# A change to a kernel

A Trainium2 kernel in Tile for eight cores. Each change is traced through the code before it is run; then its result is given, and at the end why.

## The reference

~~~python
import jax, jax.numpy as jnp
from jax import lax
import numpy as np
D_MODEL = 1024
BATCH = 1
SEQ = 512
DEPTH = 1
CHUNK = 64
N_MEM = 256
HEAD_DIM = 64
FOX_HEADS = 8
CHUNK_HEADS = 8
FOX_WIDTH = FOX_HEADS * HEAD_DIM
CHUNK_WIDTH = CHUNK_HEADS * HEAD_DIM
IN_COLS = 3 * FOX_WIDTH + FOX_HEADS + 3 * CHUNK_WIDTH
Q_BLOCK = 128
LEFT_CHUNKS = 8
REL_CLIP = 128
NUM_REL = CHUNK + REL_CLIP
MEM_HEADS = 4
MEM_HEAD_DIM = D_MODEL // MEM_HEADS
D_FF = -(-8 * D_MODEL // 768) * 256
EPS = 1e-6
NEG_INF = -1e30
kernel_name = "hybrid_fox_chunkrel_memxattn_block"
def rms_norm(x, g):
    xf = x.astype(jnp.float32)
    y = xf * lax.rsqrt(jnp.mean(xf * xf, axis=-1, keepdims=True) + EPS)
    return (y * g.astype(jnp.float32)).astype(x.dtype)
def fox_attention(q, k, v, log_f):
    B, S, H, D = q.shape
    nb = S // Q_BLOCK
    scale = D ** -0.5
    c = lax.cumsum(log_f, axis=1)
    c_keys = jnp.transpose(c, (0, 2, 1))
    k_pos = jnp.arange(S)
    q_blocks = jnp.transpose(q.reshape(B, nb, Q_BLOCK, H, D), (1, 0, 2, 3, 4))
    c_blocks = jnp.transpose(c.reshape(B, nb, Q_BLOCK, H), (1, 0, 3, 2))
    def one_block(args):
        i, q_i, c_i = args
        q_pos = i * Q_BLOCK + jnp.arange(Q_BLOCK)
        s = jnp.einsum('bqhd,bkhd->bhqk', q_i, k).astype(jnp.float32) * scale
        s = s + c_i[..., :, None] - c_keys[:, :, None, :]
        s = jnp.where((k_pos[None, :] <= q_pos[:, None])[None, None], s, NEG_INF)
        p = jax.nn.softmax(s, axis=-1)
        return jnp.einsum('bhqk,bkhd->bqhd', p.astype(v.dtype), v)
    out = lax.map(one_block, (jnp.arange(nb), q_blocks, c_blocks))
    return jnp.transpose(out, (1, 0, 2, 3, 4)).reshape(B, S, H, D)
def chunked_rel_attention(q, k, v, rel_bias):
    B, S, H, D = q.shape
    nc = S // CHUNK
    band = (LEFT_CHUNKS + 1) * CHUNK
    pad = LEFT_CHUNKS * CHUNK
    scale = D ** -0.5
    kp = jnp.pad(k, ((0, 0), (pad, 0), (0, 0), (0, 0)))
    vp = jnp.pad(v, ((0, 0), (pad, 0), (0, 0), (0, 0)))
    idx = (jnp.arange(nc) * CHUNK)[:, None] + jnp.arange(band)[None, :]
    k_band = kp[:, idx]
    v_band = vp[:, idx]
    q_c = q.reshape(B, nc, CHUNK, H, D)
    s = jnp.einsum('bnqhd,bnkhd->bhnqk', q_c, k_band).astype(jnp.float32) * scale
    dist = jnp.arange(CHUNK)[:, None] + pad - jnp.arange(band)[None, :]
    rel_idx = jnp.clip(dist, -(CHUNK - 1), REL_CLIP) + (CHUNK - 1)
    bias = rel_bias.astype(jnp.float32)[:, rel_idx]
    s = s + bias[None, :, None]
    valid = (idx - pad) >= 0
    s = jnp.where(valid[None, None, :, None, :], s, NEG_INF)
    p = jax.nn.softmax(s, axis=-1)
    o = jnp.einsum('bhnqk,bnkhd->bnqhd', p.astype(v.dtype), v_band)
    return o.reshape(B, S, H, D)
def memory_cross_attention(h, m, w_q, w_kv, w_o):
    B, S, _ = h.shape
    q = (h @ w_q).reshape(B, S, MEM_HEADS, MEM_HEAD_DIM)
    k, v = jnp.split(m @ w_kv, 2, axis=-1)
    k = k.reshape(B, N_MEM, MEM_HEADS, MEM_HEAD_DIM)
    v = v.reshape(B, N_MEM, MEM_HEADS, MEM_HEAD_DIM)
    s = jnp.einsum('bshd,bmhd->bhsm', q, k).astype(jnp.float32) * (MEM_HEAD_DIM ** -0.5)
    p = jax.nn.softmax(s, axis=-1)
    o = jnp.einsum('bhsm,bmhd->bshd', p.astype(v.dtype), v).reshape(B, S, D_MODEL)
    return o @ w_o
def swiglu(h, w_gate_up, w_down):
    g, u = jnp.split(h @ w_gate_up, 2, axis=-1)
    return (jax.nn.silu(g) * u) @ w_down
def setup_float32(seed: int = 0) -> dict:
    key = jax.random.key(0)
    ks = jax.random.split(key, 24)
    def nrm(k, shape, scale):
        return scale * jax.random.normal(k, shape, jnp.float32)
    def gain(k, n):
        return 1.0 + nrm(k, (DEPTH, n), 0.05)
    s_d = D_MODEL ** -0.5
    w_in = jnp.concatenate([
        nrm(ks[0], (DEPTH, D_MODEL, 3 * FOX_WIDTH), s_d),
        nrm(ks[1], (DEPTH, D_MODEL, FOX_HEADS), 0.1 * s_d),
        nrm(ks[2], (DEPTH, D_MODEL, 3 * CHUNK_WIDTH), s_d),
    ], axis=-1)
    b_fgate = jnp.linspace(3.0, 7.0, FOX_HEADS)[None, :] + nrm(ks[3], (DEPTH, FOX_HEADS), 0.3)
    return {
        "x": jax.random.normal(ks[4], (BATCH, SEQ, D_MODEL), jnp.float32),
        "mem": jax.random.normal(ks[5], (BATCH, N_MEM, D_MODEL), jnp.float32),
        "g_mix_pre": gain(ks[6], D_MODEL),
        "w_in": w_in,
        "b_fgate": b_fgate,
        "rel_bias": nrm(ks[7], (DEPTH, CHUNK_HEADS, NUM_REL), 0.5),
        "g_fox_out": gain(ks[8], FOX_WIDTH),
        "g_chunk_out": gain(ks[9], CHUNK_WIDTH),
        "w_out": nrm(ks[10], (DEPTH, D_MODEL, D_MODEL), s_d),
        "g_mix_post": gain(ks[11], D_MODEL),
        "g_mem_pre": gain(ks[12], D_MODEL),
        "g_mem_kv": gain(ks[13], D_MODEL),
        "w_mem_q": nrm(ks[14], (DEPTH, D_MODEL, D_MODEL), s_d),
        "w_mem_kv": nrm(ks[15], (DEPTH, D_MODEL, 2 * D_MODEL), s_d),
        "w_mem_o": nrm(ks[16], (DEPTH, D_MODEL, D_MODEL), s_d),
        "g_mem_post": gain(ks[17], D_MODEL),
        "g_ffn_pre": gain(ks[18], D_MODEL),
        "w_gate_up": nrm(ks[19], (DEPTH, D_MODEL, 2 * D_FF), s_d),
        "w_down": nrm(ks[20], (DEPTH, D_FF, D_MODEL), D_FF ** -0.5),
        "g_ffn_post": gain(ks[21], D_MODEL),
    }
def reference_float32(x, mem, g_mix_pre, w_in, b_fgate, rel_bias, g_fox_out, g_chunk_out, w_out,
              g_mix_post, g_mem_pre, g_mem_kv, w_mem_q, w_mem_kv, w_mem_o, g_mem_post,
              g_ffn_pre, w_gate_up, w_down, g_ffn_post):
    B, S, _ = x.shape
    splits = [FOX_WIDTH, 2 * FOX_WIDTH, 3 * FOX_WIDTH, 3 * FOX_WIDTH + FOX_HEADS,
              3 * FOX_WIDTH + FOX_HEADS + CHUNK_WIDTH, 3 * FOX_WIDTH + FOX_HEADS + 2 * CHUNK_WIDTH]
    for l in range(DEPTH):
        h = rms_norm(x, g_mix_pre[l])
        proj = h @ w_in[l]
        q_f, k_f, v_f, f_logit, q_c, k_c, v_c = jnp.split(proj, splits, axis=-1)
        log_f = jax.nn.log_sigmoid((f_logit + b_fgate[l]).astype(jnp.float32))
        o_f = fox_attention(q_f.reshape(B, S, FOX_HEADS, HEAD_DIM),
                            k_f.reshape(B, S, FOX_HEADS, HEAD_DIM),
                            v_f.reshape(B, S, FOX_HEADS, HEAD_DIM), log_f)
        o_c = chunked_rel_attention(q_c.reshape(B, S, CHUNK_HEADS, HEAD_DIM),
                                    k_c.reshape(B, S, CHUNK_HEADS, HEAD_DIM),
                                    v_c.reshape(B, S, CHUNK_HEADS, HEAD_DIM), rel_bias[l])
        o_f = rms_norm(o_f.reshape(B, S, FOX_WIDTH), g_fox_out[l])
        o_c = rms_norm(o_c.reshape(B, S, CHUNK_WIDTH), g_chunk_out[l])
        mix = jnp.concatenate([o_f, o_c], axis=-1) @ w_out[l]
        x = x + rms_norm(mix, g_mix_post[l])
        h = rms_norm(x, g_mem_pre[l])
        m = rms_norm(mem, g_mem_kv[l])
        ca = memory_cross_attention(h, m, w_mem_q[l], w_mem_kv[l], w_mem_o[l])
        x = x + rms_norm(ca, g_mem_post[l])
        h = rms_norm(x, g_ffn_pre[l])
        x = x + rms_norm(swiglu(h, w_gate_up[l], w_down[l]), g_ffn_post[l])
    return x
_drawn_inputs = setup_float32
def setup_float32(seed=0):
    import zlib
    import numpy as np
    out = dict(_drawn_inputs(seed))
    spreads = {}
    factors = {}
    for name, (base, spread) in spreads.items():
        noise = np.random.default_rng([zlib.crc32(name.encode()), seed]).standard_normal(out[name].shape)
        drawn = base * np.exp(spread * noise) if base else spread * noise
        out[name] = __import__('jax').numpy.asarray(drawn.astype(out[name].dtype))
    for name, factor in factors.items():
        out[name] = (out[name] * factor).astype(out[name].dtype)
    return out
def setup_inputs():
    return {k: jnp.asarray(v).astype(jnp.bfloat16) for k, v in setup_float32(0).items()}
def reference(**inputs):
    out = reference_float32(**{k: v.astype(jnp.float32) for k, v in inputs.items()})
    return jax.tree.map(lambda v: v.astype(jnp.bfloat16), out)
~~~

## The kernel

This version passes the check below. Parts that the changes do not touch are left out, as marked.

~~~python
import concourse.bass as bass
from concourse import mybir
BF = mybir.dt.bfloat16
F32 = mybir.dt.float32
ACT = mybir.ActivationFunctionType
OP = mybir.AluOpType
AX = mybir.AxisListType
NEG = -1e30
EPS = 1e-6
GROUPS = [list(range(8))]
SYNC = mybir.DependencyInfo(mybir.DependencyClass.Sync, mybir.DependencyReason.DATA)
def input_shard_spec():
# ... lines 13 to 15 left out
        "w_mem_o": (None, ("core_a", "core_b"), None),
    }
def kernel(tc, ins, outs):
    nc = tc.nc
    out = outs[0]
# ... lines 21 to 27 stand in the diff
        tc.manual_schedule(),
        tc.tile_pool(name="w", bufs=1) as wp,
        tc.tile_pool(name="rot", bufs=2) as rp,
        tc.tile_pool(name="att", bufs=4) as tp8,
        tc.tile_pool(name="dram", bufs=1, space=bass.MemoryType.DRAM) as dp,
        tc.tile_pool(name="psS", bufs=4, space=bass.MemoryType.PSUM) as pS,
        tc.tile_pool(name="psM", bufs=3, space=bass.MemoryType.PSUM) as pM,
        tc.tile_pool(name="psW", bufs=1, space=bass.MemoryType.PSUM) as pW,
    ):
        pools = {"S": pS, "M": pM, "W": pW}
        def ps(tag="M", shape=(128, 512), dt=F32):
            return pools[tag].tile(list(shape), dt, tag="ps" + tag, name="ps" + tag)
        ecm = tc.tile_pool(name="early", bufs=1)
        ep = ecm.__enter__()
        ident = wp.tile([128, 128], BF, name="ident")
        V.memset(ident[:], 0.0)
# ... lines 44 to 46 left out
        ones = wp.tile([128, 512], BF, name="ones")
        V.memset(ones[:], 1.0)
# ... lines 49 to 54 left out
        onesf = wp.tile([128, 128], F32, name="onesf")
        V.memset(onesf[:], 1.0)
        epsb = {}
        for n in (512, 1024):
            epsb[n] = wp.tile([128, 1], F32, name=f"eps{n}")
            V.memset(epsb[n][:], n * EPS)
        pair = wp.tile([128, 128], F32, name="pair")
        V.memset(pair[:], 0.0)
        mfl = wp.tile([128, 256], F32, name="mfl")
        V.memset(mfl[:], 0.0)
        nlf = wp.tile([128, 8, 2], F32, name="nlf")
# ... lines 66 to 75 stand in the diff
        S.dma_start(out=grow[0:8, :], in_=ins["g_mix_pre"][0].rearrange("(k p) -> k p", p=128))
        fkd = dp.tile([1, 2], BF, name="fkd")
# ... lines 78 to 87 stand in the diff
            P.dma_start(out=t[:], in_=x[i * 128:(i + 1) * 128, :])
            xt.append(t)
        win = ins["w_in"][0].rearrange("(k p) c -> p k c", p=128)
        cb = pid * 128 + (pid // 4) * 1032
        wf = wp.tile([128, 8, 2], BF, name="wf")
# ... lines 93 to 95 left out
        P.dma_start(out=wf[:], in_=win[:, :, bass.ds((pid % 4) * 2 + 1536, 2)])
        P.dma_start(out=wqm[:], in_=win[:, :, bass.ds(cb, 128)])
        P.dma_start(out=wkm[:], in_=win[:, :, bass.ds(cb + 512, 128)])
        P.dma_start(out=wv[:], in_=win[:, :, bass.ds(cb + 1024, 128)])
# ... lines 100 to 107 left out
        P.dma_start(out=wk[:], in_=wkv[:, :, bass.ds(hd * 256, 256)])
        P.dma_start(out=wq[:], in_=ins["w_mem_q"][0].rearrange("(k p) c -> p k c", p=128))
        P.dma_start(out=wvm[:], in_=wkv[:, :, bass.ds(hd * 256 + 1024, 256)])
        P.dma_start(out=wo[:], in_=ins["w_mem_o"][0].rearrange("(k p) c -> p k c", p=128))
        xown = ep.tile([64, 1024], BF, name="xown")
        P.dma_start(out=xown[:], in_=x[bass.ds(pid * 64, 64), :])
        wout = wp.tile([128, 8, 1024], BF, name="wout")
        wor = ins["w_out"][0].rearrange("(k p) c -> p k c", p=128)
# ... lines 116 to 128 stand in the diff
        G.dma_start(out=bfb[:], in_=ins["b_fgate"][0:1, bass.ds(h0, 2)].to_broadcast([128, 2]))
        flagb = wp.tile([128, 1], BF, name="flagb")
        G.dma_start(out=flagb[:], in_=fkd[0:1, bass.ds(gpid // 4, 1)].to_broadcast([128, 1]))
        hank = wp.tile([128, 2, 256], BF, name="hank")
        ea = extd[:]
        G.dma_start(out=hank[:], in_=bass.AP(tensor=ea.tensor, offset=ea.offset, ap=[[1, 128], [384, 2], [1, 256]]))
        gnames = ["g_mix_post", "g_mem_pre", "g_mem_kv", "g_mem_post", "g_ffn_pre"]
        for n, nm in enumerate(gnames):
            G.dma_start(out=grow[8 * n + 8:8 * n + 16, :], in_=ins[nm][0].rearrange("(k p) -> k p", p=128))
        G.dma_start(out=grow[48:52, :], in_=ins["g_fox_out"][0].rearrange("(k p) -> k p", p=128))
        G.dma_start(out=grow[52:56, :], in_=ins["g_chunk_out"][0].rearrange("(k p) -> k p", p=128))
        gprow = wp.tile([1, 1024], BF, name="gprow")
        G.dma_start(out=gprow[:], in_=ins["g_ffn_post"][:, :])
        for b in (0, 64, -64):
            G.affine_select(out=pair[:], in_=pair[:], compare_op=OP.not_equal, fill=1.0, base=b,
                            pattern=[[-1, 128]], channel_multiplier=1)
        def warm(dep, n):
            w = ps("W")
            for _ in range(n):
                T.matmul(w[:, :], lhsT=dep, rhs=ones[:], start=True, stop=True)
        def isqrt(o, i, n):
            S.activation(out=o, in_=i, func=ACT.Ln, bias=epsb[n][:])
            return S.activation(out=o, in_=o, func=ACT.Exp, scale=-0.5)
        warm(ones[:, 0:128], 6)
        gT = wp.tile([128, 56], F32, name="gT")
        gmix, gpo, gmp, gkv, gmpo, gfpre, goc = [gT[:, 8 * n:8 * n + 8] for n in range(7)]
        gps = ps("M", (128, 1024), BF)
        T.transpose(gps[:, 0:8], grow[0:8, :], ident[0:8, 0:8])
        V.tensor_scalar(out=gmix, in0=gps[:, 0:8], scalar1=32.0, scalar2=None, op0=OP.mult)
        hT = ep.tile([128, 8, 512], BF, name="hT")
        ss = wp.tile([128, 4], F32, name="ss")
        rx = wp.tile([128, 4], F32, name="rx")
        for i in range(4):
            junk = rp.tile([128, 1024], BF, name="junk")
            S.activation(out=junk[:], in_=xt[i][:], func=ACT.Square, accum_out=ss[:, i:i + 1])
            t = ps("S", (128, 1024), BF)
            for k in range(8):
                T.transpose(t[:, k * 128:k * 128 + 128], xt[i][:, k * 128:k * 128 + 128], ident[:])
            warm(xt[i][:, 0:128], 1)
            V.tensor_tensor(out=hT[:, :, i * 128:i * 128 + 128], in0=t[:].rearrange("p (a b) -> p a b", a=8),
                            in1=gmix.unsqueeze(2).to_broadcast([128, 8, 128]), op=OP.mult)
        isqrt(rx[:], ss[:], 1024)
        fps = ps("M")
        for i in range(4):
            for k in range(8):
# ... lines 174 to 184 stand in the diff
        V.tensor_copy(flag[:], flagb[:])
        bff = wp.tile([128, 2], F32, name="bff")
        V.tensor_copy(bff[:], bfb[:])
        z = wp.tile([128, 4, 2], F32, name="z")
        V.tensor_tensor(out=z[:], in0=fl[:], in1=bff[:].unsqueeze(1).to_broadcast([128, 4, 2]), op=OP.add)
        az = wp.tile([128, 4, 2], F32, name="az")
        V.scalar_tensor_tensor(out=az[:], in0=z[:], scalar=-1.0, in1=z[:], op0=OP.mult, op1=OP.max)
        lz = wp.tile([128, 4, 2], F32, name="lz")
        S.activation(out=lz[:], in_=az[:], func=ACT.Exp, scale=-1.0)
        S.activation(out=lz[:], in_=lz[:], func=ACT.Ln, bias=onesf[:, 0:1])
        V.scalar_tensor_tensor(out=nlf[:, 4:8, :], in0=z[:], scalar=0.0, in1=lz[:], op0=OP.min, op1=OP.subtract)
        V.tensor_scalar(out=nlf[:, 4:8, :], in0=nlf[:, 4:8, :], scalar1=flag[:], scalar2=-1.0, op0=OP.mult, op1=OP.mult)
        qT = wp.tile([128, 512], BF, name="qT")
        kT = wp.tile([128, 512], BF, name="kT")
        qp, kp = ps("S"), ps("S")
        for k in range(8):
            T.matmul(qp[:], lhsT=wqm[:, k, :], rhs=hT[:, k, :], start=(k == 0), stop=(k == 7))
        V.scalar_tensor_tensor(out=qT[:], in0=qp[:], scalar=0.125, in1=rbc[:], op0=OP.mult, op1=OP.mult)
        cps = ps("M")
        for j in range(4):
            T.matmul(cps[:, 0:8], lhsT=(triu if j == 0 else onesf)[:], rhs=nlf[:, 4 - j:8 - j, :], start=(j == 0), stop=(j == 3))
        c3 = cps[:, 0:8].rearrange("p (a b) -> p a b", a=4)
        for h in range(2):
            V.tensor_copy(hl[:, :, 32 * h:32 * h + 1], c3[:, :, h:h + 1])
            V.tensor_tensor(out=hl[:, :, 32 * h + 1:32 * h + 2], in0=c3[:, :, h:h + 1], in1=hl[:, :, 32 * h:32 * h + 1], op=OP.subtract)
        nflag = wp.tile([128, 1], F32, name="nflag")
        V.tensor_scalar(out=nflag[:], in0=flag[:], scalar1=-1.0, scalar2=1.0, op0=OP.mult, op1=OP.add)
        V.tensor_scalar(out=mfl[:, 0:128], in0=mk[:], scalar1=flag[:], scalar2=None, op0=OP.mult)
        V.tensor_tensor(out=hank[:], in0=hank[:], in1=farb[:].to_broadcast([128, 2, 256]), op=OP.subtract)
        for k in range(4):
            T.matmul(kp[:], lhsT=wkm[:, k, :], rhs=hT[:, k, :], start=(k == 0), stop=False)
        rps = ps("M")
# ... lines 217 to 220 left out
        bps = ps("M")
# ... lines 222 to 225 left out
        for h in range(2):
            V.scalar_tensor_tensor(out=biasT[:, h, :], in0=bps[:, h * 256:h * 256 + 256], scalar=nflag[:], in1=mfl[:], op0=OP.mult, op1=OP.add)
        V.memset(biasT[64:128, :, 0:64], NEG)
        V.tensor_tensor(out=kT[:], in0=kp[:], in1=rbc[:], op=OP.mult)
        vv = wp.tile([128, 4, 128], BF, name="vv")
        def vproj(i):
            t = ps("M")
            for k in range(8):
                T.matmul(t[:, 0:128], lhsT=hT[:, k, i * 128:i * 128 + 128], rhs=wv[:, k, :], start=(k == 0), stop=(k == 7))
            S.activation(out=vv[:, i, :], in_=t[:, 0:128], func=ACT.Copy, scale=rx[:, i:i + 1])
        oT = wp.tile([128, 512], BF, name="oT")
        pes, dgs, pts = {}, {}, {}
        def scores(i):
            q0, w = i * 128, (i + 1) * 128
            sp = [ps("S"), ps("S")]
            for h in range(2):
                T.matmul(sp[h][:, 0:w], lhsT=ones[32 * h:32 * h + 2, 0:128], rhs=crow[32 * h:32 * h + 2, 0:w], start=True, stop=True)
            for h in range(2):
                if i > 0:
                    T.matmul(sp[h][:, q0 - 128:q0], lhsT=biasT[:, h, 128:256], rhs=ident[:], start=False, stop=True, skip_group_check=True)
                T.matmul(sp[h][:, q0:w], lhsT=biasT[:, h, 0:128], rhs=ident[:], start=False, stop=True, skip_group_check=True)
            for h in range(2):
                hp = slice(64 * h, 64 * h + 64)
                T.matmul(sp[h][:, 0:w], lhsT=qT[hp, q0:w], rhs=kT[hp, 0:w], start=False, stop=True, skip_group_check=True)
            nm = tp8.tile([128, 2], F32, name="nm")
            zs = tp8.tile([128, 2], F32, name="zs")
# ... lines 252 to 274 stand in the diff
                    S.copy(pt[h][:, 0:w], t[:, 0:w])
            pts[i] = pt
        def pv(i):
            q0, w = i * 128, (i + 1) * 128
            o = ps("M")
            for j in range(i + 1):
                for h in range(2):
                    T.matmul(o[64 * h:64 * h + 64, 0:128], lhsT=vv[:, j, 64 * h:64 * h + 64], rhs=pts[i][h][:, j * 128:j * 128 + 128], start=(j == 0), stop=(j == i))
# ... lines 283 to 289 left out
        am = wp.tile([128, 8, 128], BF, name="am")
        gm16 = wp.tile([128, 8], F32, name="gm16")
        bm = wp.tile([128, 1024], BF, name="bm")
        def mem_stats():
            gps2 = ps("W", (128, 1024), BF)
            T.transpose(gps2[:, 0:56], grow[0:56, :], ident[0:56, 0:56])
            V.tensor_scalar(out=gT[:, 8:48], in0=gps2[:, 8:48], scalar1=32.0, scalar2=None, op0=OP.mult)
            V.tensor_scalar(out=goc, in0=gps2[:, 48:56], scalar1=float(512 ** 0.5), scalar2=None, op0=OP.mult)
            V.tensor_scalar(out=gm16[:], in0=gmp, scalar1=1.0 / 16, scalar2=None, op0=OP.mult)
            mj = rp.tile([128, 1024], BF, name="junk")
            S.activation(out=mj[:], in_=mem[:], func=ACT.Square, accum_out=mss[:])
            isqrt(mr[:], mss[:], 1024)
            V.tensor_scalar(out=mdg[:], in0=ident[:], scalar1=mr[:], scalar2=None, op0=OP.mult)
        def mem_t(b):
            t = ps("M")
            for k in range(4):
                kt = b * 4 + k
                T.matmul(t[:, k * 128:k * 128 + 128], lhsT=mem[:, kt * 128:kt * 128 + 128], rhs=mdg[:], start=True, stop=True)
            V.tensor_tensor(out=mT[:, b * 4:b * 4 + 4, :], in0=t[:].rearrange("p (a b) -> p a b", a=4),
                            in1=gkv[:, b * 4:b * 4 + 4].unsqueeze(2).to_broadcast([128, 4, 128]), op=OP.mult)
        def mem_wq(d):
            t = ps("M", (128, 1024), BF)
            for k in range(8):
                T.transpose(t[:, k * 128:k * 128 + 128], wq[:, k, d * 128:d * 128 + 128], ident[:])
            if d == 0:
                S.copy(wqT[:, d, :], t[:])
            else:
                V.tensor_copy(wqT[:, d, :], t[:])
        def mem_kv(s):
            t = ps("M")
            for d in range(2):
                for k in range(8):
                    T.matmul(t[:, d * 128:d * 128 + 128], lhsT=(wk, wvm)[s][:, k, d * 128:d * 128 + 128], rhs=mT[:, k, :], start=(k == 0), stop=(k == 7))
            S.copy(kvT[:, 2 * s:2 * s + 2, :].rearrange("p a b -> p (a b)"), t[:, 0:256])
        def mem_a(b):
            t = ps("M")
            for k in range(4):
                kt = b * 4 + k
                for d in range(2):
                    T.matmul(t[:, k * 128:k * 128 + 128], lhsT=wqT[:, d, kt * 128:kt * 128 + 128], rhs=kvT[:, d, :], start=(d == 0), stop=(d == 1))
            V.tensor_tensor(out=am[:, b * 4:b * 4 + 4, :], in0=t[:].rearrange("p (a b) -> p a b", a=4),
                            in1=gm16[:, b * 4:b * 4 + 4].unsqueeze(2).to_broadcast([128, 4, 128]), op=OP.mult)
        def mem_b(n):
            t = ps("M")
# ... lines 334 to 381 stand in the diff
        xTo = wp.tile([128, 512], BF, name="xTo")
        V.tensor_copy(xTo[:], t[:, 0:512])
        gpp = ps("M")
        for h in range(2):
            T.matmul(gpp[64 * h:64 * h + 64, :], lhsT=ones[0:1, 0:64], rhs=gprow[:, 512 * h:512 * h + 512], start=True, stop=True)
        gpost = wp.tile([128, 512], BF, name="gpost")
        S.activation(out=gpost[:], in_=gpp[:], func=ACT.Copy, scale=32.0)
        ecm.__exit__(None, None, None)
        lcm = tc.tile_pool(name="late", bufs=1, reuse_waits="tile")
        lp = lcm.__enter__()
        wg = lp.tile([128, 8, 352], BF, name="wg")
        wu = lp.tile([128, 8, 352], BF, name="wu")
        wd = lp.tile([128, 3, 1024], BF, name="wd")
        wdr = ins["w_down"][0]
        hold = P.dma_start(out=wg[:], in_=wgu[:, :, bass.ds(pid * 352, 352)])
        after(hold, bcopy)
        P.dma_start(out=wu[:], in_=wgu[:, :, bass.ds(pid * 352 + 2816, 352)])
        P.dma_start(out=wd[:, 0:2, :], in_=wdr[bass.ds(pid * 352, 256), :].rearrange("(k p) c -> p k c", p=128))
        P.dma_start(out=wd[0:96, 2, :], in_=wdr[bass.ds(pid * 352 + 256, 96), :])
        def r8(ap):
            return ap.rearrange("p (a b) -> p a b", a=8)
        def gb(g):
            return g.unsqueeze(2).to_broadcast([128, 8, 64])
        def rstd(src_sq, name):
            t = ps("M")
            for k in range(8):
                T.matmul(t[:, 0:64], lhsT=ones[:, 0:128], rhs=src_sq[:, k * 64:k * 64 + 64], start=(k == 0), stop=(k == 7))
            r = wp.tile([128, 64], F32, name=name)
            isqrt(r[:], t[:, 0:64], 1024)
            return r
        def rbb(r):
# ... lines 413 to 421 stand in the diff
        warm(osq[:, 0:128], 5)
        ro = wp.tile([128, 128], F32, name="ro")
        isqrt(ro[:], t[:, 0:128], 512)
        onr = rp.tile([128, 512], BF, name="tmpb")
        for b in range(2):
            V.tensor_tensor(out=onr[:, b * 256:b * 256 + 256].rearrange("p (a b) -> p a b", a=4), in0=og[:, b * 256:b * 256 + 256].rearrange("p (a b) -> p a b", a=4),
                            in1=ro[:, b * 64:b * 64 + 64].unsqueeze(1).to_broadcast([128, 4, 64]), op=OP.mult)
        def proj64(w, rhs):
            t = ps("S")
            for c in range(8):
                for k in range(8):
                    T.matmul(t[:, c * 64:c * 64 + 64], lhsT=w[:, k, c * 128:c * 128 + 128], rhs=rhs(k), start=(k == 0), stop=(k == 7))
            return t
        mix = proj64(wout, lambda k: onr[:, k * 64:k * 64 + 64])
        def post(y, g, res, name):
            sq = wp.tile([128, 512], BF, name="post_sq")
            S.activation(out=sq[:], in_=y[:], func=ACT.Square)
# ... lines 439 to 451 stand in the diff
        for k in range(8):
            for h in range(2):
                T.matmul(sc[64 * h:64 * h + 64, :], lhsT=x1[:, k * 64:k * 64 + 64],
                         rhs=aall[:, 4 * h:4 * h + 4, k, :], start=(k == 0), stop=(k == 7))
        r2p = ps("M")
        for k in range(8):
            for h in range(2):
                T.matmul(r2p[64 * h:64 * h + 64, 0:1], lhsT=x1q[:, k * 64:k * 64 + 64], rhs=ones[:, 0:1], start=(k == 0), stop=(k == 7))
# ... lines 460 to 464 left out
        pe = rp.tile([128, 512], BF, name="tmpa")
        pn = rp.tile([128, 512], BF, name="tmpb")
        rzz = wp.tile([128, 2], F32, name="rzz")
        for a in range(2):
            cs = slice(a * 256, a * 256 + 256)
            V.tensor_reduce(out=mx[:, a:a + 1], in_=sc[:, cs], axis=AX.X, op=OP.max, negate=True)
            V.tensor_scalar(out=nb[:, a:a + 1], in0=mx[:, a:a + 1], scalar1=r2[:], scalar2=None, op0=OP.mult)
        for a in range(2):
            cs = slice(a * 256, a * 256 + 256)
            S.activation(out=pe[:, cs], in_=sc[:, cs], func=ACT.Exp, scale=r2[:], bias=nb[:, a:a + 1], accum_out=zz[:, a:a + 1])
            V.reciprocal(out=rzz[:, a:a + 1], in_=zz[:, a:a + 1])
            V.tensor_scalar(out=pn[:, cs], in0=pe[:, cs], scalar1=rzz[:, a:a + 1], scalar2=None, op0=OP.mult)
        warm(x1q[:, 0:128], 7)
        ptp = ps("M", (128, 1024), BF)
        for b in range(4):
            T.transpose(ptp[:, b * 128:b * 128 + 128], pn[:, b * 128:b * 128 + 128], ident[:])
# ... lines 481 to 503 stand in the diff
                T.transpose(xb[64 * h:64 * h + 64, k * 128:k * 128 + 128], x2[:, (h * 4 + k) * 64:(h * 4 + k) * 64 + 64], ident[:])
# ... lines 505 to 556 stand in the diff
        V.scalar_tensor_tensor(out=fin[:], in0=yg[:], scalar=yr[:], in1=x2r[:], op0=OP.mult, op1=OP.add)
        fall = lp.tile([128, 8, 512], BF, name="fall")
        with tc.collective(replica_groups=GROUPS, shared_outs=[fall[:]], sems=1) as cc:
            (sem,) = cc.sems
            inc = cc.remote_dma_broadcast_einops(fall[:], fin[:], remote_sem=sem, repeat="R p f -> S p R f")
            cc.wait_inc(sem, inc, acquire=[fall[:]])
# ... lines 563 to 566 left out
~~~

## The check

Each version is built for the chip and then run in the instruction-level simulator with its race detector on. The run must end, and the outputs must be finite and agree with the reference within bounds. A version can fail by a data race, a semaphore race, a deadlock, NaN or inf, wrong values, a read of memory that it has not written, or a refusal by the build. The simulator fills memory that was never written with NaN and refuses most reads of bytes that still belong to an earlier tile. Tile gives a tile its slot at its first write; tiles of one tag take their slots in the order in which the code first writes them, while other ready work may be reordered; a deadlock over slots is found when the kernel is built.

## Change 1, to the kernel above

~~~diff
--- before.py
+++ after.py
@@ -21,7 +21,6 @@
     V, S, T, P, G = nc.vector, nc.scalar, nc.tensor, nc.sync, nc.gpsimd
     pid = nc.sync.partition_id()
     gpid = nc.gpsimd.partition_id()
-    apid = nc.scalar.partition_id()
     def after(dma, inst):
         tc.add_manual_dep(dma.ins, inst.ins.name, SYNC, reason="hold a bulk load back")
     with (
@@ -66,10 +65,8 @@
         V.memset(nlf[:, 0:4, :], 0.0)
         hl = wp.tile([128, 4, 34], BF, name="hl")
         V.memset(hl[:], 0.0)
-        identf = wp.tile([128, 128], F32, name="identf")
         G.affine_select(out=ident[:], in_=ident[:], compare_op=OP.not_equal, fill=1.0, base=0,
                         pattern=[[-1, 128]], channel_multiplier=1)
-        V.tensor_copy(identf[:], ident[:])
         x = ins["x"][0]
         xt = []
         grow = wp.tile([64, 128], BF, name="grow")
@@ -78,10 +75,6 @@
         S.dma_start(out=fkd[:], in_=fk[:])
         rb = ins["rel_bias"][0]
         extd = dp.tile([2, 384], BF, name="extd")
-        ah = (apid % 4) * 2
-        S.dma_start(out=extd[:, 64:256], in_=rb[bass.ds(ah, 2), :])
-        S.dma_start(out=extd[:, 0:64], in_=rb[bass.ds(ah, 2), 0:64])
-        S.dma_start(out=extd[:, 256:384].unsqueeze(2), in_=rb[bass.ds(ah, 2), 191:192].unsqueeze(1).to_broadcast([2, 128, 1]))
         S.preload_act_table_set("natural_log_exp_and_others")
         for i in range(4):
             t = ep.tile([128, 1024], BF, name=f"x{i}")
@@ -116,13 +109,16 @@
         for k in range(0, 8, 2):
             P.dma_start(out=wout[:, k:k + 2, :], in_=wor[:, k:k + 2, :])
         wgu = ins["w_gate_up"][0].rearrange("(k p) c -> p k c", p=128)
+        h0 = (gpid % 4) * 2
+        G.dma_start(out=extd[:, 64:256], in_=rb[bass.ds(h0, 2), :])
+        G.dma_start(out=extd[:, 0:64], in_=rb[bass.ds(h0, 2), 0:64])
+        G.dma_start(out=extd[:, 256:384].unsqueeze(2), in_=rb[bass.ds(h0, 2), 191:192].unsqueeze(1).to_broadcast([2, 128, 1]))
         G.affine_select(out=triu[:], in_=triu[:], compare_op=OP.is_ge, fill=0.0, base=0,
                         pattern=[[1, 128]], channel_multiplier=-1)
         G.affine_select(out=mk[:], in_=mk[:], compare_op=OP.is_ge, fill=NEG, base=0,
                         pattern=[[1, 128]], channel_multiplier=-1)
         G.affine_select(out=jrev[:], in_=jrev[:], compare_op=OP.not_equal, fill=1.0, base=-127,
                         pattern=[[1, 128]], channel_multiplier=1)
-        h0 = (gpid % 4) * 2
         farb = wp.tile([128, 2, 1], BF, name="farb")
         G.dma_start(out=farb[:], in_=rb[bass.ds(h0, 2), 191:192].unsqueeze(0).to_broadcast([128, 2, 1]))
         bfb = wp.tile([128, 2], BF, name="bfb")
@@ -174,11 +170,19 @@
                 T.matmul(fps[:, 2 * i:2 * i + 2], lhsT=hT[:, k, i * 128:i * 128 + 128], rhs=wf[:, k, :], start=(k == 0), stop=(k == 7))
         fl = wp.tile([128, 4, 2], F32, name="fl")
         V.tensor_tensor(out=fl[:], in0=fps[:, 0:8].rearrange("p (a b) -> p a b", a=4), in1=rx[:].unsqueeze(2).to_broadcast([128, 4, 2]), op=OP.mult)
+        rhl = wp.tile([128, 2, 4], BF, name="rhl")
+        V.tensor_copy(rhl[:, 0, :], rx[:])
+        V.tensor_tensor(out=rhl[:, 1, :], in0=rx[:], in1=rhl[:, 0, :], op=OP.subtract)
+        rhf = wp.tile([128, 2, 4], F32, name="rhf")
+        V.tensor_copy(rhf[:], rhl[:])
         rbp = ps("M")
+        dgr = wp.tile([128, 2, 4, 128], BF, name="dgr")
         for i in range(4):
-            dgf = rp.tile([128, 128], F32, name="dgf")
-            V.tensor_scalar(out=dgf[:], in0=identf[:], scalar1=rx[:, i:i + 1], scalar2=None, op0=OP.mult)
-            T.matmul(rbp[:, i * 128:i * 128 + 128], lhsT=onesf[:], rhs=dgf[:], start=True, stop=True)
+            for b in range(2):
+                V.tensor_scalar(out=dgr[:, b, i, :], in0=ident[:], scalar1=rhf[:, b, i:i + 1], scalar2=None, op0=OP.mult)
+        warm(hT[:, 0, 384:512], 2)
+        for b in range(2):
+            T.matmul(rbp[:], lhsT=ones[:, 0:128], rhs=dgr[:, b, :, :].rearrange("p a b -> p (a b)"), start=(b == 0), stop=(b == 1))
         rbc = wp.tile([128, 512], F32, name="rbc")
         S.copy(rbc[:], rbp[:])
         flag = wp.tile([128, 1], F32, name="flag")
@@ -252,23 +256,24 @@
             pe = [tp8.tile([128, 512], BF, name=f"pe{h}") for h in range(2)]
             for h in range(2):
                 V.tensor_reduce(out=nm[:, h:h + 1], in_=sp[h][:, 0:w], axis=AX.X, op=OP.max, negate=True)
-            for h in range(2):
                 S.activation(out=pe[h][:, 0:w], in_=sp[h][:, 0:w], func=ACT.Exp, bias=nm[:, h:h + 1], accum_out=zs[:, h:h + 1])
             pes[i] = (pe, zs)
-        def flip(i):
-            w = (i + 1) * 128
+        def diags(i):
             pe, zs = pes[i]
             rz = tp8.tile([128, 2], F32, name="rz")
             dg = tp8.tile([128, 2, 128], BF, name="dg")
+            for h in range(2):
+                V.reciprocal(out=rz[:, h:h + 1], in_=zs[:, h:h + 1])
+                G.tensor_scalar(out=dg[:, h, :], in0=ident[:], scalar1=rz[:, h:h + 1], scalar2=None, op0=OP.mult)
+            dgs[i] = dg
+        def flip(i):
+            w = (i + 1) * 128
             pt = [tp8.tile([128, 512], BF, name=f"pt{h}") for h in range(2)]
-            for h in range(2):
-                V.reciprocal(out=rz[:, h:h + 1], in_=zs[:, h:h + 1])
-                V.tensor_scalar(out=dg[:, h, :], in0=ident[:], scalar1=rz[:, h:h + 1], scalar2=None, op0=OP.mult)
             for h in range(2):
                 t = ps("M")
                 for j in range(i + 1):
                     cs = slice(j * 128, j * 128 + 128)
-                    T.matmul(t[:, cs], lhsT=pe[h][:, cs], rhs=dg[:, h, :], start=True, stop=True)
+                    T.matmul(t[:, cs], lhsT=pes[i][0][h][:, cs], rhs=dgs[i][:, h, :], start=True, stop=True)
                 if h == 0:
                     V.tensor_copy(pt[h][:, 0:w], t[:, 0:w])
                 else:
@@ -334,48 +339,49 @@
             for d in range(2):
                 T.matmul(t[:], lhsT=kvT[:, 2 + d, :], rhs=wo[:, d, n * 512:n * 512 + 512], start=(d == 0), stop=(d == 1))
             return S.copy(bm[:, n * 512:n * 512 + 512], t[:])
+        mem_stats()
         scores(3)
+        scores(2)
         vproj(0)
         vproj(1)
-        scores(2)
+        diags(3)
         vproj(2)
         vproj(3)
         flip(3)
+        diags(2)
         scores(1)
+        mem_t(0)
+        flip(2)
         pv(3)
-        flip(2)
+        diags(1)
         scores(0)
+        mem_t(1)
+        flip(1)
         pv(2)
-        mem_stats()
-        flip(1)
+        diags(0)
+        mem_wq(1)
+        flip(0)
         pv(1)
-        flip(0)
+        mem_wq(0)
         pv(0)
         orecv = wp.tile([128, 8, 64], BF, name="orecv")
         with tc.collective(replica_groups=GROUPS, shared_outs=[orecv[:]], sems=1) as cc:
             (sem,) = cc.sems
             inc = cc.remote_dma_broadcast_einops(orecv[:], oT[:].rearrange("p (s f) -> p s f", s=8), remote_sem=sem, rearrange="R p S f -> S p R f")
             cc.wait_inc(sem, inc, acquire=[orecv[:]])
-        mem_t(0)
-        mem_t(1)
-        mem_wq(0)
-        mem_wq(1)
-        mem_kv(0)
-        mem_a(0)
-        mem_a(1)
         aall = wp.tile([128, 8, 8, 128], BF, name="aall")
         ball = wp.tile([128, 8, 1024], BF, name="ball")
-        with tc.collective(replica_groups=GROUPS, shared_outs=[aall[:]], sems=1, stream="w") as cc:
-            (sem,) = cc.sems
-            inc = cc.remote_dma_broadcast_einops(aall[:].rearrange("p r k s -> p r (k s)"), am[:].rearrange("p k s -> p (k s)"), remote_sem=sem, repeat="R p f -> S p R f")
-            cc.wait_inc(sem, inc, acquire=[aall[:]])
-        mem_kv(1)
-        mem_b(0)
-        bcopy = mem_b(1)
-        with tc.collective(replica_groups=GROUPS, shared_outs=[ball[:]], sems=1, stream="w") as cc:
-            (sem,) = cc.sems
-            inc = cc.remote_dma_broadcast_einops(ball[:], bm[:], remote_sem=sem, repeat="R p f -> S p R f")
-            cc.wait_inc(sem, inc, acquire=[ball[:]])
+        with tc.collective(replica_groups=GROUPS, shared_outs=[aall[:], ball[:]], sems=2, stream="w") as cc:
+            mem_kv(0)
+            mem_a(0)
+            mem_a(1)
+            inca = cc.remote_dma_broadcast_einops(aall[:].rearrange("p r k s -> p r (k s)"), am[:].rearrange("p k s -> p (k s)"), remote_sem=cc.sems[0], repeat="R p f -> S p R f")
+            mem_kv(1)
+            mem_b(0)
+            bcopy = mem_b(1)
+            incb = cc.remote_dma_broadcast_einops(ball[:], bm[:], remote_sem=cc.sems[1], repeat="R p f -> S p R f")
+            cc.wait_inc(cc.sems[0], inca, acquire=[aall[:]])
+            cc.wait_inc(cc.sems[1], incb, acquire=[ball[:]])
         t = ps("M", (128, 1024), BF)
         for k in range(8):
             T.transpose(t[:, k * 64:k * 64 + 64], xown[:, k * 128:k * 128 + 128], ident[0:64, 0:64])
@@ -413,9 +419,9 @@
             return r[:].unsqueeze(1).to_broadcast([128, 8, 64])
         of = orecv[:].rearrange("p a b -> p (a b)")
         osq = wp.tile([128, 512], BF, name="post_sq")
-        V.tensor_tensor(out=osq[:], in0=of, in1=of, op=OP.mult)
+        S.activation(out=osq[:], in_=of, func=ACT.Square)
         og = rp.tile([128, 512], BF, name="tmpa")
-        G.tensor_tensor(out=r8(og[:]), in0=orecv[:], in1=gb(goc), op=OP.mult)
+        V.tensor_tensor(out=r8(og[:]), in0=orecv[:], in1=gb(goc), op=OP.mult)
         t = ps("M")
         for k in range(8):
             T.matmul(t[:, (k // 4) * 64:(k // 4) * 64 + 64], lhsT=ones[:, 0:128], rhs=osq[:, k * 64:k * 64 + 64], start=(k % 4 == 0), stop=(k % 4 == 3))
@@ -439,13 +445,17 @@
             yg = wp.tile([128, 512], F32, name="post_yg")
             V.tensor_tensor(out=r8(yg[:]), in0=r8(y[:]), in1=gb(g), op=OP.mult)
             r = rstd(sq, name + "r")
-            warm(sq[:, 0:128], 7)
+            warm(sq[:, 0:128], 5)
             u = wp.tile([128, 512], F32, name="post_u")
             V.tensor_tensor(out=r8(u[:]), in0=r8(yg[:]), in1=rbb(r), op=OP.mult)
             xn = wp.tile([128, 512], BF, name=name + "x")
             V.tensor_tensor(out=xn[:], in0=u[:], in1=res[:], op=OP.add)
             return xn
         x1 = post(mix, gpo, xTo, "p1")
+        gcomb = wp.tile([128, 8], F32, name="gcomb")
+        G.tensor_tensor(out=gcomb[:], in0=gmpo, in1=gfpre, op=OP.mult)
+        x1g = wp.tile([128, 512], BF, name="x1g")
+        G.tensor_tensor(out=r8(x1g[:]), in0=r8(x1[:]), in1=gb(gfpre), op=OP.mult)
         x1q = wp.tile([128, 512], BF, name="post_sq")
         V.tensor_tensor(out=x1q[:], in0=x1[:], in1=x1[:], op=OP.mult)
         sc = ps("S")
@@ -481,23 +491,40 @@
         pT = wp.tile([128, 4, 128], BF, name="pT")
         V.tensor_copy(pT[:].rearrange("p a b -> p (a b)"), ptp[:, 0:512])
         ca = proj64(ball, lambda k: pT[:, k % 4, (k // 4) * 64:(k // 4) * 64 + 64])
-        x2 = post(ca, gmpo, x1, "p2")
-        x2q = wp.tile([128, 512], BF, name="post_sq")
-        V.tensor_tensor(out=x2q[:], in0=x2[:], in1=x2[:], op=OP.mult)
-        x2g = rp.tile([128, 512], BF, name="tmpa")
-        V.tensor_tensor(out=r8(x2g[:]), in0=r8(x2[:]), in1=gb(gfpre), op=OP.mult)
-        r3 = rstd(x2q, "r3")
-        warm(x2q[:, 0:128], 8)
-        sdummy = wp.tile([128, 1], F32, name="sdummy")
-        S.activation(out=sdummy[:], in_=r3[:, 0:1], func=ACT.Silu)
-        h3 = rp.tile([128, 512], BF, name="tmpb")
-        V.tensor_tensor(out=r8(h3[:]), in0=r8(x2g[:]), in1=rbb(r3), op=OP.mult)
-        hall = lp.tile([128, 8, 512], BF, name="hall")
-        with tc.collective(replica_groups=GROUPS, shared_outs=[hall[:]], sems=1) as cc:
-            (sem,) = cc.sems
-            inc = cc.remote_dma_broadcast_einops(hall[:], h3[:], remote_sem=sem, repeat="R p f -> S p R f")
-            cc.wait_inc(sem, inc, acquire=[hall[:]])
-        warm(h3[:, 0:128], 14)
+        hA = lp.tile([128, 8, 256], BF, name="hA")
+        hB = lp.tile([128, 8, 256], BF, name="hB")
+        r3a = lp.tile([128, 8, 64], F32, name="r3a")
+        with tc.collective(replica_groups=GROUPS, shared_outs=[hA[:], hB[:], r3a[:]], sems=3) as cc:
+            sq = wp.tile([128, 512], BF, name="post_sq")
+            S.activation(out=sq[:], in_=ca[:], func=ACT.Square)
+            ygg = wp.tile([128, 512], F32, name="post_yg")
+            V.tensor_tensor(out=r8(ygg[:]), in0=r8(ca[:]), in1=gb(gcomb[:]), op=OP.mult)
+            rr = rstd(sq, "p2r")
+            warm(sq[:, 0:128], 6)
+            xg = rp.tile([128, 512], BF, name="tmpa")
+            incs = []
+            for b, dst in enumerate((hA, hB)):
+                hs = slice(256 * b, 256 * b + 256)
+                u = rp.tile([128, 256], F32, name="hu")
+                V.tensor_tensor(out=u[:].rearrange("p (a b) -> p a b", a=4), in0=ygg[:, hs].rearrange("p (a b) -> p a b", a=4),
+                                in1=rr[:].unsqueeze(1).to_broadcast([128, 4, 64]), op=OP.mult)
+                V.tensor_tensor(out=xg[:, hs], in0=u[:], in1=x1g[:, hs], op=OP.add)
+                incs.append(cc.remote_dma_broadcast_einops(dst[:], xg[:, hs], remote_sem=cc.sems[b], repeat="R p f -> S p R f"))
+            yg = wp.tile([128, 512], F32, name="post_u")
+            V.tensor_tensor(out=r8(yg[:]), in0=r8(ca[:]), in1=gb(gmpo), op=OP.mult)
+            V.tensor_tensor(out=r8(yg[:]), in0=r8(yg[:]), in1=rbb(rr), op=OP.mult)
+            x2 = wp.tile([128, 512], BF, name="p2x")
+            V.tensor_tensor(out=x2[:], in0=yg[:], in1=x1[:], op=OP.add)
+            x2q = wp.tile([128, 512], BF, name="post_sq")
+            V.tensor_tensor(out=x2q[:], in0=x2[:], in1=x2[:], op=OP.mult)
+            warm(xg[:, 0:128], 7)
+            r3 = rstd(x2q, "r3")
+            S.preload_act_table_set("silu_and_others")
+            incs.append(cc.remote_dma_broadcast_einops(r3a[:], r3[:], remote_sem=cc.sems[2], repeat="R p f -> S p R f"))
+            cc.wait_inc(cc.sems[0], incs[0], acquire=[hA[:]])
+            cc.wait_inc(cc.sems[1], incs[1], acquire=[hB[:]])
+            cc.wait_inc(cc.sems[2], incs[2], acquire=[r3a[:]])
+        r3f = r3a[:].rearrange("p a b -> p (a b)")
         xb = ps("M", (128, 1024), BF)
         for h in range(2):
             for k in range(4):
@@ -505,52 +532,72 @@
         x2r = lp.tile([128, 512], BF, name="x2r")
         S.copy(x2r[:], xb[:, 0:512])
         act = lp.tile([128, 3, 512], BF, name="act")
+        ht = [(hA, k) for k in range(4)] + [(hB, k) for k in range(4)]
+        accs = {}
+        def gu(t3, which, k0):
+            n = 128 if t3 < 2 else 96
+            if k0 == 0:
+                accs[t3, which] = ps("S" if t3 < 2 else "M")
+            a, w = accs[t3, which], (wg, wu)[which]
+            for k in range(k0, k0 + 4):
+                T.matmul(a[0:n, :], lhsT=w[:, k, t3 * 128:t3 * 128 + n], rhs=ht[k][0][:, :, ht[k][1] * 64:ht[k][1] * 64 + 64], start=(k == 0), stop=(k == 7))
+        def gate_out(t3):
+            n = 128 if t3 < 2 else 96
+            gs = rp.tile([128, 512], F32, name="gs")
+            V.tensor_tensor(out=gs[0:n, :], in0=accs[t3, 0][0:n, :], in1=r3f[0:n, :], op=OP.mult)
+            sg = rp.tile([128, 512], BF, name="sg")
+            S.activation(out=sg[0:n, :], in_=gs[0:n, :], func=ACT.Silu)
+            sr = rp.tile([128, 512], F32, name="sr")
+            G.tensor_tensor(out=sr[0:n, :], in0=sg[0:n, :], in1=r3f[0:n, :], op=OP.mult)
+            return sr
+        def up_out(t3, sr):
+            n = 128 if t3 < 2 else 96
+            V.tensor_tensor(out=act[0:n, t3, :], in0=accs[t3, 1][0:n, :], in1=sr[0:n, :], op=OP.mult)
+        for t3 in range(2):
+            for w in range(2):
+                gu(t3, w, 0)
         for t3 in range(3):
-            n = 128 if t3 < 2 else 96
-            gp = ps("S")
-            up = ps("S")
-            for k in range(8):
-                T.matmul(gp[0:n, :], lhsT=wg[:, k, t3 * 128:t3 * 128 + n], rhs=hall[:, :, k * 64:k * 64 + 64], start=(k == 0), stop=(k == 7))
-            sg = rp.tile([128, 512], BF, name="sg")
-            S.activation(out=sg[0:n, :], in_=gp[0:n, :], func=ACT.Silu)
-            for k in range(8):
-                T.matmul(up[0:n, :], lhsT=wu[:, k, t3 * 128:t3 * 128 + n], rhs=hall[:, :, k * 64:k * 64 + 64], start=(k == 0), stop=(k == 7))
-            V.tensor_tensor(out=act[0:n, t3, :], in0=up[0:n, :], in1=sg[0:n, :], op=OP.mult)
+            if t3 == 2:
+                gu(2, 0, 0)
+            gu(t3, 0, 4)
+            sr = gate_out(t3)
+            if t3 == 2:
+                gu(2, 1, 0)
+            gu(t3, 1, 4)
+            up_out(t3, sr)
+        S.preload_act_table_set("natural_log_exp_and_others")
         y = ps("W")
-        parts = []
-        for pc in range(4):
-            part = rp.tile([128, 8, 2, 64], BF, name="part")
-            for b in range(2):
-                c = pc + 4 * b
-                t = ps("S")
-                for t3 in range(3):
-                    n = 128 if t3 < 2 else 96
-                    T.matmul(t[:], lhsT=wd[0:n, t3, c * 128:c * 128 + 128], rhs=act[0:n, t3, :], start=(t3 == 0), stop=(t3 == 2))
-                o = part[:, :, b, :]
-                if b == 0:
-                    V.tensor_copy(o, r8(t[:]))
-                else:
-                    S.copy(o, r8(t[:]))
-            prec = lp.tile([128, 8, 2, 64], BF, name=f"prec{pc}")
-            with tc.collective(replica_groups=GROUPS, shared_outs=[prec[:]], sems=1) as cc:
-                (sem,) = cc.sems
-                inc = cc.remote_dma_broadcast_einops(prec[:].rearrange("p r b f -> p r (b f)"), part[:].rearrange("p s b f -> p s (b f)"), remote_sem=sem, rearrange="R p S f -> S p R f")
-                cc.wait_inc(sem, inc, acquire=[prec[:]])
-            parts.append(prec)
+        precs = [lp.tile([128, 8, 2, 64], BF, name=f"prec{pc}") for pc in range(4)]
+        with tc.collective(replica_groups=GROUPS, shared_outs=[p_[:] for p_ in precs], sems=4) as cc:
+            incs = []
+            for pc in range(4):
+                part = lp.tile([128, 8, 2, 64], BF, name=f"part{pc}")
+                for b in range(2):
+                    c = pc + 4 * b
+                    t = ps("S")
+                    for t3 in range(3):
+                        n = 128 if t3 < 2 else 96
+                        T.matmul(t[:], lhsT=wd[0:n, t3, c * 128:c * 128 + 128], rhs=act[0:n, t3, :], start=(t3 == 0), stop=(t3 == 2))
+                    o = part[:, :, b, :]
+                    if b == 0:
+                        V.tensor_copy(o, r8(t[:]))
+                    else:
+                        S.copy(o, r8(t[:]))
+                incs.append(cc.remote_dma_broadcast_einops(precs[pc][:].rearrange("p r b f -> p r (b f)"), part[:].rearrange("p s b f -> p s (b f)"), remote_sem=cc.sems[pc], rearrange="R p S f -> S p R f"))
+            for pc in range(4):
+                cc.wait_inc(cc.sems[pc], incs[pc], acquire=[precs[pc][:]])
         for pc in range(4):
             for r in range(8):
                 for b in range(2):
-                    T.matmul(y[64 * b:64 * b + 64, pc * 128:pc * 128 + 128], lhsT=parts[pc][:, r, b, :], rhs=ident[:],
+                    T.matmul(y[64 * b:64 * b + 64, pc * 128:pc * 128 + 128], lhsT=precs[pc][:, r, b, :], rhs=ident[:],
                              start=(pc == 0 and r == 0), stop=True, skip_group_check=True)
         yj = rp.tile([128, 512], BF, name="tmpa")
         yss = wp.tile([128, 1], F32, name="yss")
         S.activation(out=yj[:], in_=y[:], func=ACT.Square, accum_out=yss[:])
-        sdummy2 = wp.tile([128, 1], F32, name="sdummy2")
-        yg = lp.tile([128, 512], F32, name="yg")
+        yg = wp.tile([128, 512], F32, name="post_yg")
         V.tensor_tensor(out=yg[:], in0=y[:], in1=gpost[:], op=OP.mult)
         yp = ps("M")
         T.matmul(yp[:, 0:1], lhsT=pair[:], rhs=yss[:], start=True, stop=True)
-        S.activation(out=sdummy2[:], in_=yss[:], func=ACT.Ln, bias=epsb[1024][:])
         yr = wp.tile([128, 1], F32, name="yr")
         isqrt(yr[:], yp[:, 0:1], 1024)
         fin = rp.tile([128, 512], BF, name="tmpb")
~~~

### Trace

1. The hunks in order:
- `apid` goes.
- `identf` and its copy go.
- The three `extd` DMAs move from S to G, and `h0` moves up.
- `dgf` (fp32, tag in `rp`) becomes `rhl`, `rhf` and `dgr`. `rbp` is built by two 512-column bf16 matmuls.
- `flip` is split into `diags` (G writes `dg`) and `flip`.
- The attention and memory calls are reordered. The `aall` and `ball` collectives merge, with two semaphores.
- The `osq` and `og` engines change, and a warm count drops.
- `gcomb` and `x1g` are added on G.
- The `hall` collective becomes `hA`, `hB`, `r3a` with three semaphores, with compute inside.
- gate/up is rewritten, using four S banks and two M tiles.
- Four part collectives become one with four semaphores. `yg` moves to tag `post_yg`.

2. Removed names. `identf` was read only by the `dgf` line among those printed, and `apid` only by `ah`. Left-out ranges could name them, and nothing printed shows that. Nothing printed after the change names either, nor `hall`, `parts`, `dgf` or `ah`.

3. `extd`. Does `hank` read written bytes? The columns are 0:64, 64:256 and 256:384, all 384 of both rows. The `hank` pattern reaches 127+255=382 in a row. Two DMAs on one queue are not ordered by the queue (the Trainium skill, DMA page), so a semaphore is needed. Both sides go through the tile `extd` (`ea = extd[:]`, `tensor=ea.tensor`), which is tracked. `h0` is now defined before its first use, from `gpid`, the register of the same engine. There is no cast: everything is BF.

4. `rbp`. `rhl[:,0]` = bf16(rx) and `rhl[:,1]` = rx minus that, so the pair keeps about 16 bits. `rhf` is the fp32 copy used as the scalar. `dgr[:, b, i, :]` is the diagonal for block i. The matmul with b=0 starts and b=1 accumulates, over 512 fp32 columns, which is one bank. Ones times the diagonals gives rx of token i*128+c in every row. Is the bf16 diagonal lossy? The values are already bf16, or the residue rounded to bf16, so no.

5. `diags`. The G operands are `ident`, `rz` and `dg`, all SBUF, so GpSimd touches no PSUM. Order: diags(3) before flip(3), diags(2) before flip(2), diags(1) before flip(1), diags(0) before flip(0). `pes[i]` is set by `scores(i)`, which comes earlier each time. Tags `dg`, `rz`, `pe0`, `pt0` have four slots for four calls. S banks: `qp`,`kp` then scores(3) fill 4. scores(2) takes the `qp`,`kp` slots, whose readers (the `qT` and `kT` writes) were issued before. scores(1) takes those of scores(3), whose last reader is the Exp.

6. Memory branch. `mem_stats` now precedes scores and reads `grow[0:56]`. The DMAs for rows 8:56 precede it in code, so they are tracked. mem_t(0) reads `mdg`, written in `mem_stats`. `mem_wq(1)` before `mem_wq(0)` writes disjoint `wqT` rows. `mem_kv(0)` follows both `mem_t` and both `mem_wq`. Its M tiles are evacuated inside each helper. The later `T.transpose` to `t` uses an M slot, free by then.

7. Merged w collective. Can increments be confused? `inca` uses `cc.sems[0]` and `incb` uses `cc.sems[1]`, each with its own wait and acquire. Both sends precede both waits in the code, so no core waits for a send that lies behind its own wait. `bcopy` is still returned by mem_b(1) before `after(hold, bcopy)`, and `bcopy` does not depend on `wg`, so there is no cycle.

8. Second residual. `gmpo` and `gfpre` each carry 32. xg = ca·gmpo·gfpre·rr + x1·gfpre = gfpre·x2, the old `x2g`. `r3` comes from x2 squared, and x2 = ca·gmpo·rr + x1, as in `post`. `xg` halves: b=0 columns 0:256 (k 0..3), b=1 columns 256:512. The first broadcast reads only 0:256 while V writes 256:512, so no overlap. Tag `post_sq` has one slot: `x2q` waits for the Square's readers, which are `rstd(sq)` and `warm(sq)`, both issued before. `yg` takes `post_u`, last read in `post(mix)`. `r3` stays in `wp`, so its send reads stable bytes. Three semaphores serve three sends.

9. Activation tables. `rstd(x2q, "r3")` uses Ln and Exp, and the Silu preload follows it. The second preload follows all three gates, before the final `isqrt`. The Trainium skill (ScalarE page) puts cheap functions such as copy in every set. The set name `silu_and_others` is the only unverified string, and the printed code does not show its legality.

10. gate/up. Prologue: gu(0,0),gu(0,1),gu(1,0),gu(1,1) with k 0..3 use 4 S banks, read from `hA`. Trip t3=0: gu(0,0,4) does k=4..7 from `hB`, stop at 7. gate_out multiplies PSUM by `r3f`. Column r*64+j of `hA[:, :, k*64:k*64+64]` is token j of core r, and `r3f` flattens r then j the same way. t3=2: gu(2,0,0) and gu(2,1,0) open M tiles, n=96. M holds `xb` plus two, which is three. Every group has its own bank, so `start` clears no neighbour. up_out gives up·silu(gate·r3)·r3, which is right. It takes one PSUM input per V op, and G reads only `sg` and `r3f` in SBUF.

11. Part collective. `t = ps("S")` reuses banks read by gate_out and up_out, already issued. Each `part{pc}` has its own slot, and the receivers are separate. All four sends come before the waits. Reduction: y is started once in each 64-row half at pc=0, r=0, and the later columns find cleared bits, as the Trainium skill's PSUM page states for one `first_mm` per bank and quadrant. The final `yg` in `post_yg` follows the last reader of `ygg`.

12. Space. Growth: `dgr` 2048, `x1g` 1024, `r3a` 2048, `hu` 2048, `gs` 4096, `sr` 4096, parts +4096. Shrinkage: `identf` 512, `dgf` 1024, `yg` 2048. Net is about +15.5 KiB. The printed late pool is 5632+5632+6144+4096+4096+2048+1024+3072+8192+8192+8192 = 56320 bytes. Printed `wp` is about 82.7 thousand, `rp` 20480, `att` about 18.8 thousand, together roughly 178 thousand. The unseen allocations (`wqm`, `wkm`, `wv`, `wk`, `wq`, `wvm`, `wo`, `mem`, `mT`, `wqT` and others) are about 36 thousand. If all stood in `wp` the total would be about 214 thousand against about 212,800. If the dead-early weights stand in `early`, under the 55 KiB late pool, it fits with room. The lines that decide are left out, so this stays an open risk.

13. Weighing. No race, count error or wrong formula was found. The riskiest new access is the remote write to `hA`/`hB` while `xg` is still half written. The disjoint `hs` slices and the separate `cc.sems[b]` close it. The remaining risk is a build refusal over SBUF space or the table-set name. The forecast is a pass.

Verdict before the run: it passes the check (chance of passing: 75 in 100).

### Result

The version passed the check.

## Why change 1 passed

A near version gave wrong values:

~~~text
AssertionError: relative error 3.330994e-01 > 2e-2
assert 0.3330993632848246 < 0.02
~~~

From that version to this one:

~~~diff
--- before.py
+++ after.py
@@ -455,9 +455,6 @@
         gcomb = wp.tile([128, 8], F32, name="gcomb")
         G.tensor_tensor(out=gcomb[:], in0=gmpo, in1=gfpre, op=OP.mult)
-        G.tensor_scalar(out=gcomb[:], in0=gcomb[:], scalar1=1.0 / 32, scalar2=None, op0=OP.mult)
-        gf1 = wp.tile([128, 8], F32, name="gf1")
-        G.tensor_scalar(out=gf1[:], in0=gfpre, scalar1=1.0 / 32, scalar2=None, op0=OP.mult)
         x1g = wp.tile([128, 512], BF, name="x1g")
-        G.tensor_tensor(out=r8(x1g[:]), in0=r8(x1[:]), in1=gb(gf1[:]), op=OP.mult)
+        G.tensor_tensor(out=r8(x1g[:]), in0=r8(x1[:]), in1=gb(gfpre), op=OP.mult)
         x1q = wp.tile([128, 512], BF, name="post_sq")
         V.tensor_tensor(out=x1q[:], in0=x1[:], in1=x1[:], op=OP.mult)
~~~

The place that the near version broke is the scale of the second residual. `isqrt` returns 1/sqrt(sum + n·eps), not 1/sqrt(mean + eps). The missing sqrt(1024) = 32 must therefore come from the gains, which get it once in `V.tensor_scalar(out=gT[:, 8:48], in0=gps2[:, 8:48], scalar1=32.0, ...)`.

This version needs both 32s. The one in `gmpo` completes `rr`, and the one in `gfpre` completes `r3`. `G.tensor_tensor(out=gcomb[:], in0=gmpo, in1=gfpre, op=OP.mult)` and `in1=gb(gfpre)` keep both, so `xg` = `gfpre`·x2. `gate_out` then multiplies the gate by `r3f`, and the up branch gets `r3f` through `sr`.

The near version divided `gcomb` by 32 and used `gf1` = `gfpre`/32. Its two terms agreed with each other, but gate and up were both 32 times too small. The up factor alone would nearly cancel in the last norm. `ACT.Silu` is not linear, so silu(g/32) is close to g/64 and the gate's shape is lost. The result is finite, with relative error 3.330994e-01 against 2e-2, and the differing lines are only these scalings. The rule comes from the code.

On a chip. No chip run of this version is shown, and a pass in the simulator leaves that open.

The trace in hindsight. The forecast was right. Step 8 decided it: "`gmpo` and `gfpre` each carry 32" and `xg` = `gfpre`·x2, the old `x2g`. Step 10 followed the other half, up·silu(gate·r3)·r3. Those scales are exactly what the near version got wrong, although step 13 ranked the `hA`/`hB` sends as riskiest instead.

The net growth of 15872 bytes over the tiles that step 12 lists and the late pool's 56320 bytes recount correctly.

Step 12 rested on left-out allocations and a guess of about 36 thousand bytes. Step 9 left the name `silu_and_others` open. Step 2 left open unseen uses of `identf` and `apid`. The pass settles all three for the build. In steps 7 and 11 `cc.wait_inc` only declares a count, so its place after the sends holds no engine.

To carry over. When a normalisation is split so that its rstd is applied after a projection, count the sqrt(n) factors on every term up to the nonlinearity. A later norm hides a constant scale where everything between is linear and the scaled mean square stays large against its eps.
